# A change to a kernel

A Trainium2 kernel in raw Bass. Each change is traced through the code before it is run; then its result is given, and at the end why.

## The inputs

From the reference program:

~~~python
D_MODEL = 1024
BATCH = 1
SEQ = 512
DEPTH = 1
HEAD_DIM = 64
NSA_HEADS = 8
NSA_KV_HEADS = 2
NSA_REP = NSA_HEADS // NSA_KV_HEADS
CMP_LEN = 32
CMP_STRIDE = 16
CMP_HID = 256
SEL_LEN = 64
SEL_TOPN = 16
WINDOW = 512
SEL_FORCE = 1e4
MLA_HEADS = 8
Q_LORA = 256
KV_LORA = 128
QK_NOPE = 64
QK_ROPE = 32
V_DIM = 64
ROPE_THETA = 10000.0
N_BUCKETS = 32
MAX_DISTANCE = 2048
PEER_HEADS = 8
PEER_NKEYS = 128
PEER_EXPERTS = PEER_NKEYS * PEER_NKEYS
PEER_QDIM = 256
PEER_TOPK = 16
PEER_CHUNK = 128
Q_BLOCK = 128
EPS = 1e-6
NEG = -1e30
NSA_WIDTH = NSA_HEADS * HEAD_DIM
MLA_WIDTH = MLA_HEADS * V_DIM
KV_WIDTH = NSA_KV_HEADS * HEAD_DIM
IN_SIZES = (NSA_WIDTH,) + (KV_WIDTH,) * 6 + (3 * NSA_HEADS, Q_LORA, KV_LORA, QK_ROPE)
IN_TOTAL = NSA_WIDTH + 6 * KV_WIDTH + 3 * NSA_HEADS + Q_LORA + KV_LORA + QK_ROPE
kernel_name = "hymba_nsa_mla_peer_block"
_drawn_inputs = setup_inputs
def setup_inputs(seed: int = 0) -> dict:
    key = jax.random.key(seed)
    k = jax.random.split(key, 26)
    L = DEPTH
    def nrm(kk, shape, scale):
        return jax.random.normal(kk, shape, jnp.float32) * scale
    def gain(kk, shape):
        return 1.0 + 0.05 * jax.random.normal(kk, shape, jnp.float32)
    positions = (jnp.arange(SEQ, dtype=jnp.int32)[None, :]
                 + jax.random.randint(k[1], (BATCH, 1), 0, 4096, dtype=jnp.int32))
    return {
        "x": nrm(k[0], (BATCH, SEQ, D_MODEL), 1.0),
        "positions": positions,
        "norm1_g": gain(k[2], (L, D_MODEL)),
        "w_in": nrm(k[3], (L, D_MODEL, IN_TOTAL), D_MODEL ** -0.5),
        "cmp_pos": nrm(k[4], (L, CMP_LEN, HEAD_DIM), 0.1),
        "cmp_k_w1": nrm(k[5], (L, CMP_LEN * HEAD_DIM, CMP_HID), (CMP_LEN * HEAD_DIM) ** -0.5),
        "cmp_k_w2": nrm(k[6], (L, CMP_HID, HEAD_DIM), CMP_HID ** -0.5),
        "cmp_v_w1": nrm(k[7], (L, CMP_LEN * HEAD_DIM, CMP_HID), (CMP_LEN * HEAD_DIM) ** -0.5),
        "cmp_v_w2": nrm(k[8], (L, CMP_HID, HEAD_DIM), CMP_HID ** -0.5),
        "t5_bias": nrm(k[9], (N_BUCKETS, NSA_HEADS), 0.5),
        "q_norm_g": gain(k[10], (L, Q_LORA)),
        "w_q_up": nrm(k[11], (L, Q_LORA, MLA_HEADS * (QK_NOPE + QK_ROPE)), Q_LORA ** -0.5),
        "kv_norm_g": gain(k[12], (L, KV_LORA)),
        "w_kv_up": nrm(k[13], (L, KV_LORA, MLA_HEADS * (QK_NOPE + V_DIM)), KV_LORA ** -0.5),
        "grp_norm_nsa": gain(k[14], (L, NSA_WIDTH)),
        "grp_norm_mla": gain(k[15], (L, MLA_WIDTH)),
        "w_out": nrm(k[16], (L, NSA_WIDTH + MLA_WIDTH, D_MODEL), (NSA_WIDTH + MLA_WIDTH) ** -0.5),
        "norm2_g": gain(k[17], (L, D_MODEL)),
        "peer_wq": nrm(k[18], (L, D_MODEL, PEER_HEADS * PEER_QDIM), D_MODEL ** -0.5),
        "peer_keys1": nrm(k[19], (L, PEER_NKEYS, PEER_QDIM // 2), (PEER_QDIM // 2) ** -0.5),
        "peer_keys2": nrm(k[20], (L, PEER_NKEYS, PEER_QDIM // 2), (PEER_QDIM // 2) ** -0.5),
        "peer_u": nrm(k[21], (L, PEER_EXPERTS, D_MODEL), D_MODEL ** -0.5),
        "peer_v": nrm(k[22], (L, PEER_EXPERTS, D_MODEL), PEER_HEADS ** -0.5),
        "final_g": gain(k[23], (D_MODEL,)),
    }
def setup_inputs(seed=0):
    import zlib
    import numpy as np
    out = dict(_drawn_inputs(seed))
    spreads = {}
    factors = {}
    for name, (base, spread) in spreads.items():
        noise = np.random.default_rng([zlib.crc32(name.encode()), seed]).standard_normal(out[name].shape)
        drawn = base * np.exp(spread * noise) if base else spread * noise
        out[name] = jnp.asarray(drawn.astype(out[name].dtype))
    for name, factor in factors.items():
        out[name] = (out[name] * factor).astype(out[name].dtype)
    return out
~~~

## The kernel

This version passes the check below. Parts that the changes do not touch are left out, as marked.

~~~python
from contextlib import ExitStack
import numpy as np
import concourse.bass as bass
from concourse import mybir
F32 = mybir.dt.float32
F32R = mybir.dt.float32r
BF16 = mybir.dt.bfloat16
I32 = mybir.dt.int32
U32 = mybir.dt.uint32
ALU = mybir.AluOpType
ACT = mybir.ActivationFunctionType
X = mybir.AxisListType.X
P = 128
D = 1024
S = 512
QT = S // P
KD = D // P
DH = 64
HEADS = 8
GROUPS = 2
NSA_W = HEADS * DH
CMP_LEN, CMP_STRIDE, CMP_HID = 32, 16, 256
N_CMP = (S - CMP_LEN) // CMP_STRIDE + 1
# ... lines 24 to 30 left out
EPS = 1e-6
NEG = -1e30
BUCKETS = 32
R_CQ, R_CKV, R_VS, R_VW, R_KR, R_G = 0, 256, 384, 512, 640, 672
ROW_W = 696
C_KC, C_VC, C_KS, C_KW, C_Q = 0, 1, 2, 3, 4
# ... lines 37 to 50 left out
class Region:
    def __init__(self, nc, start, end):
        self.nc, self.at, self.end = nc, start, end
    def take(self, name, shape, dt=F32):
        size = int(np.prod(shape[1:])) * (2 if dt == BF16 else 4)
        tensor = self.nc.alloc_sbuf_tensor_at(name, shape, dt, offset=self.at)
        self.at += (size + 31) // 32 * 32
        assert self.at <= self.end, (name, self.at, self.end)
        return tensor
def project(nc, io, m, psum):
    with ExitStack() as ctx:
        sb = m.scratch().take
        def sem(name):
            return ctx.enter_context(nc.semaphore(name))
        xn = m.late().take("xn", [P, QT, D])
# ... lines 66 to 70 left out
        pairs = m.mla_values().take("pairs", [P, 2, GROUPS, S])
# ... lines 72 to 83 left out
        stat = sb("stat", [P, 4, 4])
        lat = sb("lat", [P, QT, 384])
        junk = sb("junk", [P, D])
# ... lines 87 to 99 left out
        neg_ok, eye_ok, ones_ok = sem("neg_ok"), sem("eye_ok"), sem("ones_ok")
        block = ctx.enter_context(nc.Block())
# ... lines 102 to 307 left out
def latents(nc, io, m, psum):
    with ExitStack() as ctx:
        sb = m.scratch().take
        def sem(name):
            return ctx.enter_context(nc.semaphore(name))
# ... lines 313 to 326 left out
        block = ctx.enter_context(nc.Block())
        @block.scalar
        def _(act):
            for t in range(QT):
                act.wait_ge(up_mm, t + 1)
                for b in range(2):
                    act.activation(qf[:, t, 4 * b:4 * b + 4, :].rearrange("p h d -> p (h d)"),
                                   psum[:, 4 * (t % 2) + b, 0:4 * QK], ACT.Copy).then_inc(upq_ok, 1)
            act.activation(m.gate[:, :, :], m.rows[:, :, R_G:ROW_W], ACT.Exp, scale=-1.0).then_inc(gate_e, 1)
            act.wait_ge(red_ok, 1)
            act.activation(trig[:, :, :, :].rearrange("p c t d -> p (c t d)"),
                           red[:, :, :].rearrange("p c n -> p (c n)"), ACT.Sin).then_inc(trig_ok, 1)
            for u in range(0, 2 * HEADS, 2):
                act.wait_ge(qkT_mm, u + 1)
                act.activation(m.qmT[:, u // 2, :], psum[0:QK, u % 8, :], ACT.Copy).then_inc(qkT_a, 1)
        @block.vector
        def _(dve):
            chain = [0]
            def link(ins):
                chain[0] += 1
                ins.then_inc(step, 1)
                dve.wait_ge(step, chain[0])
# ... lines 349 to 357 left out
            src = ang[:, :, :].rearrange("p t d -> p (t d)").unsqueeze(1).to_broadcast([P, 2, QT * HALF])
            for c in (TWO_PI_HI, TWO_PI_MID, TWO_PI_LO):
                link(dve.scalar_tensor_tensor(out=red[:, :, :], in0=turns[:, :, :], scalar=-c, in1=src,
                                              op0=ALU.mult, op1=ALU.add))
                src = red[:, :, :]
# ... lines 363 to 375 left out
            for n, (xx, tt) in enumerate(((k1, cos), (k2, sin), (k1, sin), (k2, cos))):
                dve.tensor_tensor(kpart[:, n], xx, tt, ALU.mult).then_inc(step, 1)
# ... lines 378 to 385 left out
            for t in range(QT):
# ... lines 387 to 389 left out
                for n, (xx, tt) in enumerate(((q1, cos_t), (q2, sin_t), (q1, sin_t), (q2, cos_t))):
                    dve.tensor_tensor(part[:, n, t], xx, tt, ALU.mult).then_inc(step, 1)
                    chain[0] += 1
            dve.wait_ge(step, chain[0])
            for t in range(QT):
                dve.tensor_tensor(qf[:, t, :, NOPE:NOPE + HALF], part[:, 0, t], part[:, 1, t], ALU.subtract
                                  ).then_inc(q_rot, 1)
                dve.tensor_tensor(qf[:, t, :, NOPE + HALF:QK], part[:, 2, t], part[:, 3, t], ALU.add).then_inc(q_rot, 1)
# ... lines 398 to 401 left out
        def _(pe):
# ... lines 403 to 416 left out
            pe.wait_ge(k_rot, QT)
            pe.wait_ge(q_rot, 2 * QT)
            for u in range(2 * HEADS):
                if u >= 8:
                    pe.wait_ge(qkT_a if u % 2 == 0 else qkT_v, (u - 8) // 2 + 1)
                for t in range(QT):
                    mm = pe.transpose(psum[0:QK, u % 8, t * P:(t + 1) * P], (qf if u % 2 == 0 else kf)[:, t, u // 2, :],
# ... lines 424 to 439 stand in the diff
            return ctx.enter_context(nc.semaphore(name))
# ... lines 441 to 468 stand in the diff
                i, b, h = units[u]
                if u >= S_N:
                    pe.wait_ge(s_in, u - S_N + 1)
                bank, q = psum[:, S_BANK + u % S_N, :], slice(i * P, (i + 1) * P)
                if b == 0:
                    r = slice(h * DH, (h + 1) * DH)
                    for n in range(4):
                        mm = pe.matmul(bank[:, n * N_CMP:(n + 1) * N_CMP], m.qT[r, n, q], m.kcT[r, :],
                                       start=True, stop=True)
                elif b < 3:
                    r = slice(h // 4 * DH, (h // 4 + 1) * DH)
                    mm = pe.matmul(bank[:, 0:(i + 1) * P], m.qT[r, h % 4, q], m.kT[r, b - 1, 0:(i + 1) * P],
                                   start=True, stop=True)
                else:
                    mm = pe.matmul(bank[:, 0:(i + 1) * P], m.qmT[:, h, q], m.kmT[:, h, 0:(i + 1) * P],
                                   start=True, stop=True)
# ... lines 485 to 491 stand in the diff
                    if b == 0:
# ... lines 493 to 523 stand in the diff
                if 2 <= s < n_units + 2:
                    turn(s - 2)
                if s >= 3:
# ... lines 527 to 533 stand in the diff
                    if s >= 3:
                        act.wait_ge(t_mm, s - 2)
                    if b == 0:
                        act.activation(pr[:, s % 3, 0:4 * N_CMP], sc[:, s % 3, 0:4 * N_CMP], ACT.Exp).then_inc(e_ok, 1)
# ... lines 538 to 546 stand in the diff
            def link(ins):
# ... lines 548 to 574 stand in the diff
                    if s >= 3:
                        dve.wait_ge(e_ok, s - 2)
                    bank, w = psum[:, S_BANK + s % S_N, :], (i + 1) * P
                    j0 = S - w
                    if b == 0:
                        out = sc[:, s % 3, 0:4 * N_CMP].rearrange("p (h n) -> p h n", h=4)
                        c0 = S - P + CMP_LEN - 1 - i * P
                        bias = m.bias[:, 4 * h:4 * h + 4, c0:c0 + (N_CMP - 1) * CMP_STRIDE + 1:CMP_STRIDE]
                        link(dve.tensor_tensor(out, bank[:, 0:4 * N_CMP].rearrange("p (h n) -> p h n", h=4), bias,
                                               ALU.add))
                        link(dve.tensor_reduce(top[:, s, :], out, X, ALU.max))
                        dve.tensor_tensor(out, out, top[:, s, :].unsqueeze(2).to_broadcast([P, 4, N_CMP]),
                                          ALU.subtract).then_inc(s_in, 1)
                    elif b < 3:
                        dve.tensor_tensor_reduce(sc[:, s % 3, 0:w], bank[:, 0:w], m.bias[:, h, j0:S], -1.0, 3.0e38,
                                                 ALU.add, ALU.min, top[:, s, 0:1]).then_inc(s_in, 1)
# ... lines 591 to 722 stand in the diff
    for k in range(KD):
        for w, x in ((w_hi, x_hi), (w_hi, x_lo), (w_lo, x_hi)):
            mm = pe.matmul(bank, w[:, k, :], x[:, k, :], start=(i == 0), stop=(i == n - 1))
            i += 1
    return mm
def peer_scores(nc, io, m, psum):
    with ExitStack() as ctx:
        sb = m.scratch().take
        def sem(name):
            return ctx.enter_context(nc.semaphore(name))
        raw = sb("wq_raw", [P, 2, KD, P])
        hi = sb("wq_hi", [P, 2, KD, P], F32R)
        lo = sb("wq_lo", [P, 2, KD, P], F32R)
# ... lines 736 to 739 left out
        hi_ok, lo_ok, q_mm, q_ok, s_mm, s_ok = (
            sem("wqhi_ok"), sem("wqlo_ok"), sem("pq_mm"), sem("pq_ok"), sem("ps_mm"), sem("ps_ok"))
        block = ctx.enter_context(nc.Block())
        rounds = PH
        @block.sync
        def _(sp):
            sp.dma_start(keys[:, :, :], io.keysT).then_inc(keys_in, 16)
            for c in range(2):
                sp.dma_start(raw[:, c], io.wq[c]).then_inc(raw_in[c], 16)
            with sp.Fori(1, rounds) as h:
                for c in range(2):
                    sp.wait_ge(lo_ok, 2 * h - 1 + c)
                    sp.dma_start(raw[:, c], io.wq[bass.ds(2 * h + c, 1)].rearrange("o p k n -> p (o k) n")
                                 ).then_inc(raw_in[c], 16)
        @block.scalar
        def _(act):
            def split(h, c):
                act.wait_ge(raw_in[c], 16 * h + 16)
                act.activation(hi[:, c].rearrange("p k n -> p (k n)"), raw[:, c].rearrange("p k n -> p (k n)"),
                               ACT.Copy).then_inc(hi_ok, 1)
            split(0, 0)
            split(0, 1)
            def queries(h, c):
                act.wait_ge(q_mm, 2 * h + 1 + c)
                act.activation(qp[:, c, :], psum[:, c, :], ACT.Copy).then_inc(q_ok, 1)
# ... lines 765 to 771 left out
        def _(dve):
            def split(h, c):
                dve.wait_ge(hi_ok, 2 * h + 1 + c)
                dve.tensor_tensor(lo[:, c].rearrange("p k n -> p (k n)"), raw[:, c].rearrange("p k n -> p (k n)"),
                                  hi[:, c].rearrange("p k n -> p (k n)").bitcast(F32), ALU.subtract).then_inc(lo_ok, 1)
# ... lines 777 to 792 left out
        def _(pe):
# ... lines 794 to 818 left out
def experts(nc, io, m, psum):
    with ExitStack() as ctx:
        sb = m.scratch().take
        def sem(name):
            return ctx.enter_context(nc.semaphore(name))
        raw = sb("u_raw", [P, 2, KD, P])
        hi = sb("u_hi", [P, 2, KD, P], F32R)
        lo = sb("u_lo", [P, 2, KD, P], F32R)
# ... lines 827 to 829 left out
        hi_ok, lo_ok, a_mm, a_ok = sem("uhi_ok"), sem("ulo_ok"), sem("a_mm"), sem("a_ok")
# ... lines 831 to 833 left out
        hot_ok, is1_ok, w_mm, w_ok, w_out = sem("hot_ok"), sem("is1_ok"), sem("w_mm"), sem("w_ok"), [sem("w_out0"), sem("w_out1")]
        iota_ok = sem("iota_ok")
        block = ctx.enter_context(nc.Block())
# ... lines 837 to 845 left out
        def _(sp):
# ... lines 847 to 882 left out
        def _(pool):
            pool.iota(m.iota[:, :], pattern=[[1, P]], base=0, channel_multiplier=0,
                      allow_small_or_imprecise_dtypes=True).then_inc(iota_ok, 1)
            pool.iota(m.iota4[:, :, :], pattern=[[1, P], [0, QUAD]], base=0, channel_multiplier=0,
                      allow_small_or_imprecise_dtypes=True).then_inc(iota_ok, 1)
        @block.scalar
        def _(act):
            def split(r, c):
                act.wait_ge(raw_in[c], 16 * r + 16)
                act.activation(hi[:, c].rearrange("p k n -> p (k n)"), raw[:, c].rearrange("p k n -> p (k n)"),
                               ACT.Copy).then_inc(hi_ok, 1)
# ... lines 894 to 938 left out
        def _(dve):
            def split(r, c):
                dve.wait_ge(hi_ok, 2 * r + 1 + c)
                dve.tensor_tensor(lo[:, c].rearrange("p k n -> p (k n)"), raw[:, c].rearrange("p k n -> p (k n)"),
                                  hi[:, c].rearrange("p k n -> p (k n)").bitcast(F32), ALU.subtract).then_inc(lo_ok, 1)
            STEPS = 14
            low = -3.0e38
            def route(r):
                n = [0]
                def link(ins, before_max=False):
                    n[0] += 1
                    ins.then_inc(r_step, 1)
                    dve.wait_ge(r_step, r * STEPS + n[0])
                    if before_max:
                        dve.memset(m.pause[:, :], 0.0)
# ... lines 954 to 977 left out
                for c in range(2):
                    ins = dve.tensor_tensor(m.pick[:, c], m.rcf[:, c, :].unsqueeze(2).to_broadcast([P, TOPK, TOPK]),
                                            m.iota[:, 0:TOPK].unsqueeze(1).to_broadcast([P, TOPK, TOPK]), ALU.is_equal)
                link(ins)
                for c in range(2):
                    ins = dve.tensor_tensor(m.pick[:, c], m.pick[:, c],
# ... lines 984 to 1021 left out
            def hots(r, n, first=False):
# ... lines 1023 to 1031 left out
                for g in range(3):
                    ins = dve.tensor_tensor(m.hot1[:, n % 2, g], m.is1[:, n % 2], row(m.slot_gate[:, g]), ALU.mult)
# ... lines 1034 to 1083 left out
def combine(nc, io, m, psum):
    with ExitStack() as ctx:
        sb = m.scratch().take
        def sem(name):
            return ctx.enter_context(nc.semaphore(name))
        raw, x2, fg = m.v_raw, m.x2_back, m.final_gain
        hi = sb("v_hi", [P, 2, D], F32R)
        lo = sb("v_lo", [P, 2, D], F32R)
# ... lines 1092 to 1097 left out
        junk = early.take("fjunk", [P, D])
        stat = early.take("fstat", [P, 4, QT])
# ... lines 1100 to 1102 left out
        vhi_ok, vlo_ok, wa_ok, wahi_ok, walo_ok, o_mm = (
# ... lines 1104 to 1106 left out
        block = ctx.enter_context(nc.Block())
        @block.sync
        def _(sp):
# ... lines 1110 to 1135 left out
        def _(pool):
# ... lines 1137 to 1155 left out
        def _(act):
            def split(r, c, first=False):
                act.wait_ge(v_in[c], 16 * r + 16)
                if not first:
                    act.wait_ge(o_mm, 2 * r - 1 + c)
                act.activation(hi[:, c, :], raw[:, c, :], ACT.Copy).then_inc(vhi_ok, 1)
                act.wait_ge(wa_ok, 2 * r + 1 + c)
                act.activation(wa_hi[:, c, :], wa[:, c, :], ACT.Copy).then_inc(wahi_ok, 1)
# ... lines 1164 to 1176 left out
        def _(dve):
            def split(r, c, first=False):
                dve.wait_ge(ag_in[c], 32 * r + 32)
                if not first:
                    dve.wait_ge(walo_ok, 2 * r - 1 + c)
                    dve.wait_ge(wahi_ok, 2 * r - 1 + c)
                dve.tensor_tensor(wa[:, c, :], acts[:, c, :], gates[:, c, :], ALU.mult).then_inc(wa_ok, 1)
                dve.wait_ge(vhi_ok, 2 * r + 1 + c)
                dve.tensor_tensor(lo[:, c, :], raw[:, c, :], hi[:, c, :].bitcast(F32), ALU.subtract).then_inc(vlo_ok, 1)
                dve.wait_ge(wahi_ok, 2 * r + 1 + c)
                dve.tensor_tensor(wa_lo[:, c, :], wa[:, c, :], wa_hi[:, c, :].bitcast(F32), ALU.subtract
                                  ).then_inc(walo_ok, 1)
# ... lines 1189 to 1208 left out
        def _(pe):
            def tile(r, c, first=False, last=False):
                pe.wait_ge(vlo_ok, 2 * r + 1 + c)
                pe.wait_ge(walo_ok, 2 * r + 1 + c)
                for t in range(QT):
                    ts = slice(t * P, (t + 1) * P)
                    for b in range(2):
                        bs = slice(b * S, (b + 1) * S)
# ... lines 1217 to 1219 left out
                mm.then_inc(o_mm, 1)
# ... lines 1221 to 1227 left out
def hymba_peer_layer(nc, io, until=6):
    KB = 1024
    m = Memory()
    base = (nc.sbuf_base + 63) // 64 * 64
    end = nc.sbuf_usable_end
    shared = base + 1 * KB
    late = shared + 32 * KB
    rows = late + 16 * KB
    rest = rows + 16 * KB
    top = Region(nc, base, shared)
    m.eye = top.take("eye", [P, P])
    m.iota = top.take("iota", [P, P])
    m.early = lambda: Region(nc, shared, late)
    m.late = lambda: Region(nc, late, rows)
# ... lines 1242 to 1244 left out
    m.seen = kept.take("seen", [P, 1])
    m.bias = kept.take("bias", [P, HEADS, BIAS_W])
    m.rows = kept.take("rows", [P, QT, ROW_W])
# ... lines 1248 to 1250 left out
    m.vc = kept.take("vc", [N_CMP, GROUPS * DH])
    m.gate = kept.take("gate", [P, QT, 3 * HEADS])
    m.lstat = kept.take("lstat", [P, 3, 2 * QT])
    m.lsum = kept.take("lsum", [P, QT])
    m.inv = kept.take("inv", [P, HALF])
    m.pos = kept.take("pos", [P, QT], I32)
    values_at = kept.at
    m.mla_values = lambda: Region(nc, values_at, values_at + 8 * KB)
    m.vm = kept.take("vm", [P, QT, HEADS * DH])
    attend_free = kept.at
# ... lines 1261 to 1268 stand in the diff
            return m
        early = m.early()
# ... lines 1271 to 1285 stand in the diff
        m.dense = Region(nc, late, end).take("dense", [P, 2, NKEYS, CHUNK])
        after = late + 2 * NKEYS * CHUNK * 4
        before = Region(nc, late, after)
        m.ps = before.take("peer_s", [P, QT * PH * 2, NKEYS])
        m.cur = before.take("cur", [P, 2, NKEYS])
        m.cur2 = before.take("cur2", [P, 2, NKEYS])
        m.best = before.take("best", [P, 2, TOPK])
        m.where = before.take("where", [P, 2, TOPK], U32)
# ... lines 1294 to 1303 left out
        m.scratch = lambda: Region(nc, after, end)
# ... lines 1305 to 1321 left out
        m.v_in = [own.enter_context(nc.semaphore("v_in0")), own.enter_context(nc.semaphore("v_in1"))]
        m.x2_in = own.enter_context(nc.semaphore("x2_in"))
        m.scratch = lambda: Region(nc, slots.at, end)
# ... lines 1325 to 1327 left out
        m.scratch = lambda: Region(nc, ahead.at, late + NKEYS * CHUNK * 4)
# ... lines 1329 to 1338 left out
def layout(inputs):
# ... lines 1340 to 1347 left out
    q, kc, vc, ks, vs, kw, vw, gates, cq, ckv, kr = cuts
    q = q.reshape(D, GROUPS, HEADS // GROUPS, DH).transpose(0, 2, 1, 3).reshape(D, NSA_W)
    kv_up = a["w_kv_up"][0].reshape(KV_LORA, HEADS, 2, NOPE).transpose(0, 2, 1, 3).reshape(KV_LORA, -1)
    pairs = a["cmp_pos"][0].reshape(LP, P).T
# ... lines 1352 to 1368 left out
        "w_out": tiles(a["w_out"][0]),
# ... lines 1370 to 1376 left out
class Dram:
    def __init__(self, nc, arrays):
# ... lines 1379 to 1381 left out
        def scratch(name, shape):
# ... lines 1383 to 1398 left out
        self.grp_gain = given("grp_gain")
        self.w_out = given("w_out")
        self.g2 = given("g2")
# ... lines 1402 to 1408 left out
        self.x2 = scratch("x2", (S, D))
# ... lines 1410 to 1420 left out
~~~

## The check

Each version is built for the chip and then run in the instruction-level simulator with its race detector on. The run must end, and the outputs must be finite and agree with the reference within bounds. A version can fail by a data race, a semaphore race, a deadlock, NaN or inf, wrong values, a read of memory that it has not written, or a refusal by the build. The simulator fills memory that was never written with NaN and refuses most reads of bytes that still belong to an earlier tile. The race detector takes semaphore waits and drains, with what follows from them, as order. Queue order serves between TensorE's matmuls and transposes, except in the row-tile case below; on another engine it does not order a compute instruction's write after an earlier compute instruction's read, whatever the distance. It also counts as data races, when nothing orders them, two engines on one PSUM bank and 32-partition quadrant, reads included; two matmuls from different row tiles of one tiling mode into one bank and quadrant; and two Pool instructions in which different Q7 cores both read or both write the same 16 partitions, the cores being counted from each operand's start partition. A wait on an engine's compute instruction covers its earlier compute instructions. Most reads of SBUF or PSUM bytes last written under another tensor's name are refused, padding included.

## Change 1, to the kernel above

~~~diff
--- before.py
+++ after.py
@@ -424,16 +424,14 @@
                                       m.eye[:, :])
                 mm.then_inc(qkT_mm, 1)
 def attend(nc, io, m, psum):
-    units = []
-    for i in range(QT):
-        units += [(i, 0, g) for g in range(GROUPS)]
-        units += [(i, b, (n % 2) * 4 + n // 2) for b in (1, 2) for n in range(HEADS)]
-        units += [(i, 3, h) for h in range(HEADS)]
-    last = {}
-    for u, (i, b, _) in enumerate(units):
-        last[(i, b)] = u
-    branches = [(i, b) for i in range(QT) for b in range(4)]
+    kinds = [(0, g) for g in range(GROUPS)]
+    kinds += [(b, h) for h in range(HEADS) for b in (1, 2)]
+    kinds += [(3, h) for h in range(HEADS)]
+    pairs = [(i, QT - 1 - i) for i in range(QT // 2)]
+    units = [(i, b, h) for pair in pairs for b, h in kinds for i in pair]
     n_units = len(units)
+    outs = [(i, c) for pair in pairs for c in range(2) for i in pair]
+    finish = [max(u for u, (ui, b, _) in enumerate(units) if ui == i and (b == 3) == (c == 1)) for i, c in outs]
     with ExitStack() as ctx:
         sb = m.scratch().take
         def sem(name):
@@ -441,28 +439,52 @@
         sc = sb("sc", [P, 3, S])
         pr = sb("pr", [P, 3, S])
         prT = sb("prT", [P, 3, S])
+        cprT = sb("cprT", [N_CMP, 2, GROUPS, S])
         top = sb("top", [P, n_units, 4])
-        sums = sb("sums", [P, QT, 4, HEADS])
-        fac = sb("fac", [P, QT, 4, HEADS])
-        tmp = sb("tmp", [P, NSA_W])
-        s_mm, s_in, e_ok, c_step = sem("s_mm"), sem("s_in"), sem("e_ok"), sem("c_step")
-        t_mm, t_v, t_a, o_mm, o_in = sem("t_mm"), sem("t_v"), sem("t_a"), sem("o_mm"), sem("o_in")
+        sums = sb("sums", [P, n_units, 4])
+        fac = sb("fac", [P, n_units, 4])
+        scale = sb("scale", [P, 3, P])
+        og = sb("og", [P, 2, S])
+        sq = sb("sq", [P, 2, S])
+        sq2 = sb("sq2", [P, S // 2])
+        s_mm, s_in, e_ok, c_step, d_ok = sem("s_mm"), sem("s_in"), sem("e_ok"), sem("c_step"), sem("d_ok")
+        t_mm, t_v, t_a, v_mm = sem("t_mm"), sem("t_v"), sem("t_a"), sem("v_mm")
+        og_ok, sq_ok, half_ok, ssq_ok, ohi_ok, olo_ok = (
+            sem("og_ok"), sem("sq_ok"), sem("half_ok"), sem("ssq_ok"), sem("ohi_ok"), sem("olo_ok"))
+        seen_ok = sem("seen_ok")
         block = ctx.enter_context(nc.Block())
         S_BANK, T_BANK, O_BANK = 0, 3, 5
-        S_N, T_N, O_N = 3, 2, 2
+        S_N, T_N, O_N = 3, 2, 3
+        def valued(u):
+            return sum(b != 0 for _, b, _ in units[:u + 1])
+        def by_vector(u):
+            return u % 4 in (0, 3)
         def copied(eng, u):
-            eng.wait_ge(t_v if u % 2 == 0 else t_a, u // 2 + 1)
+            n = sum(by_vector(v) == by_vector(u) for v in range(u + 1))
+            eng.wait_ge(t_v if by_vector(u) else t_a, n)
         def copy_out(eng, u):
-            i, b, _ = units[u]
+            i, b, g = units[u]
             eng.wait_ge(t_mm, u + 1)
-            if u >= 3:
-                eng.wait_ge(o_mm, u - 2)
-            rows, w = (N_CMP, S) if b == 0 else (P, (i + 1) * P)
-            src, dst = psum[0:rows, T_BANK + u % T_N, 0:w], prT[0:rows, u % 3, 0:w]
-            if u % 2 == 0:
+            if b == 0:
+                rows, w, dst = N_CMP, S, cprT[:, u % 2, g, :]
+                if u >= n_units // 2:
+                    eng.wait_ge(v_mm, valued(finish[1]))
+            else:
+                rows, w = P, (i + 1) * P
+                dst = prT[:, u % 3, 0:w]
+                if u >= 3 and units[u - 3][1]:
+                    eng.wait_ge(v_mm, valued(u - 3))
+            src = psum[0:rows, T_BANK + u % T_N, 0:w]
+            if by_vector(u):
                 nc.vector.tensor_copy(dst, src).then_inc(t_v, 1)
             else:
                 nc.scalar.activation(dst, src, ACT.Copy).then_inc(t_a, 1)
+        @block.sync
+        def _(sp):
+            sp.dma_start(m.gain[:, 0, :], io.grp_gain).then_inc(m.gain_in, 16)
+            sp.dma_start(m.gain[:, 1, :], io.g2).then_inc(m.gain_in, 16)
+            for k in range(2):
+                sp.dma_start(m.wo_raw[:, k, :], io.w_out[:, k, :]).then_inc(m.wo_in[k], 16)
         @block.tensor
         def _(pe):
             def scores(u):
@@ -485,7 +507,7 @@
                 mm.then_inc(s_mm, 1)
             def turn(u):
                 i, b, _ = units[u]
-                pe.wait_ge(e_ok, u + 1)
+                pe.wait_ge(d_ok, u + 1)
                 if u >= T_N:
                     copied(pe, u - T_N)
                 for n in range(4 if b == 0 else i + 1):
@@ -493,31 +515,32 @@
                         mm = pe.transpose(psum[0:N_CMP, T_BANK + u % T_N, n * P:(n + 1) * P],
                                           pr[:, u % 3, n * N_CMP:(n + 1) * N_CMP], m.eye[:, :])
                     else:
-                        mm = pe.transpose(psum[:, T_BANK + u % T_N, n * P:(n + 1) * P],
-                                          pr[:, u % 3, n * P:(n + 1) * P], m.eye[:, :])
+                        mm = pe.matmul(psum[:, T_BANK + u % T_N, n * P:(n + 1) * P],
+                                       pr[:, u % 3, n * P:(n + 1) * P], scale[:, u % 3, :], start=True, stop=True)
                 mm.then_inc(t_mm, 1)
             def values(u):
                 i, b, h = units[u]
                 copied(pe, u)
-                bi = branches.index((i, b))
-                if bi >= O_N:
-                    pe.wait_ge(o_in, bi - O_N + 1)
-                bank = psum[:, O_BANK + bi % O_N, :]
                 if b == 0:
-                    for n in range(4):
-                        hh = h * 4 + n
-                        mm = pe.matmul(bank[:, hh * DH:(hh + 1) * DH], prT[0:N_CMP, u % 3, n * P:(n + 1) * P],
-                                       m.vc[:, h * DH:(h + 1) * DH], start=True, stop=True)
-                else:
-                    for n in range(i + 1):
-                        if b < 3:
-                            lo = (R_VS, R_VW)[b - 1] + h // 4 * DH
-                            v = m.rows[:, n, lo:lo + DH]
-                        else:
-                            v = m.vm[:, n, h * DH:(h + 1) * DH]
-                        mm = pe.matmul(bank[:, h * DH:(h + 1) * DH], prT[:, u % 3, n * P:(n + 1) * P], v,
-                                       start=(n == 0), stop=(n == i))
-                mm.then_inc(o_mm, 1)
+                    return
+                o = outs.index((i, int(b == 3)))
+                if o >= O_N:
+                    pe.wait_ge(og_ok, o - O_N + 1)
+                    pe.wait_ge(sq_ok, o - O_N + 1)
+                out = psum[h % 2 * DH:(h % 2 + 1) * DH, O_BANK + o % O_N, h // 2 * P:(h // 2 + 1) * P]
+                if b == 1:
+                    g = h // 4
+                    pe.matmul(out, m.vc[:, g * DH:(g + 1) * DH], cprT[:, u % 2, g, h % 4 * P:(h % 4 + 1) * P],
+                              start=True, stop=False)
+                for n in range(i + 1):
+                    if b < 3:
+                        lo = (R_VS, R_VW)[b - 1] + h // 4 * DH
+                        v = m.rows[:, n, lo:lo + DH]
+                    else:
+                        v = m.vm[:, n, h * DH:(h + 1) * DH]
+                    mm = pe.matmul(out, v, prT[:, u % 3, n * P:(n + 1) * P],
+                                   start=(b == 3 and n == 0), stop=(b != 1 and n == i))
+                mm.then_inc(v_mm, 1)
             for s in range(n_units + 3):
                 if s < n_units:
                     scores(s)
@@ -527,7 +550,7 @@
                     values(s - 3)
         @block.scalar
         def _(act):
-            for s in range(n_units + 3):
+            for s in range(n_units + 5):
                 if s < n_units:
                     i, b, h = units[s]
                     act.wait_ge(s_in, s + 1)
@@ -538,9 +561,32 @@
                     else:
                         w = (i + 1) * P
                         act.activation(pr[:, s % 3, 0:w], sc[:, s % 3, 0:w], ACT.Exp, bias=top[:, s, 0:1], scale=-1.0,
-                                       accum_out=sums[:, i, b, h:h + 1]).then_inc(e_ok, 1)
-                if s >= 2 and s % 2 == 1 and s - 2 < n_units:
+                                       accum_out=sums[:, s, 0:1]).then_inc(e_ok, 1)
+                if 2 <= s < n_units + 2 and not by_vector(s - 2):
                     copy_out(act, s - 2)
+                if s >= 5 and s - 5 in finish:
+                    o = finish.index(s - 5)
+                    i, c = outs[o]
+                    act.wait_ge(og_ok, o + 1)
+                    if o >= 2:
+                        act.wait_ge(half_ok, o - 1)
+                    act.activation(sq[:, o % 2, :], psum[:, O_BANK + o % O_N, :], ACT.Square).then_inc(sq_ok, 1)
+                    act.activation(m.o_hi[:, 4 * c:4 * c + 4, i * P:(i + 1) * P],
+                                   og[:, o % 2, :].rearrange("p (k n) -> p k n", k=4), ACT.Copy).then_inc(ohi_ok, 1)
+        @block.gpsimd
+        def _(pool):
+            for o, (i, c) in enumerate(outs):
+                pool.wait_ge(sq_ok, o + 1)
+                if o:
+                    pool.wait_ge(ssq_ok, o)
+                pool.tensor_tensor(sq2[:, :], sq[:, o % 2, 0:S // 2], sq[:, o % 2, S // 2:S], ALU.add).then_inc(half_ok, 1)
+                pool.wait_ge(half_ok, o + 1)
+                pool.tensor_tensor(m.ssq[:, c, i * P:(i + 1) * P], sq2[:, 0:P], sq2[:, P:2 * P], ALU.add).then_inc(ssq_ok, 1)
+                pool.wait_ge(ohi_ok, o + 1)
+                pool.tensor_tensor(m.o_lo[:, 4 * c:4 * c + 4, i * P:(i + 1) * P],
+                                   og[:, o % 2, :].rearrange("p (k n) -> p k n", k=4),
+                                   m.o_hi[:, 4 * c:4 * c + 4, i * P:(i + 1) * P].bitcast(F32), ALU.subtract
+                                   ).then_inc(olo_ok, 1)
         @block.vector
         def _(dve):
             chain = [0]
@@ -548,27 +594,28 @@
                 chain[0] += 1
                 ins.then_inc(c_step, 1)
                 dve.wait_ge(c_step, chain[0])
-            def combine(bi):
-                i, b = branches[bi]
-                dve.wait_ge(e_ok, last[(i, b)] + 1)
-                f = fac[:, i, b, :]
-                link(dve.reciprocal(f, sums[:, i, b, :]))
-                if b < 3:
-                    link(dve.tensor_tensor(f, f, m.gate[:, i, :].rearrange("p (h b) -> p b h", b=3)[:, b, :], ALU.mult))
-                if b == 0 and i == 0:
-                    link(dve.tensor_scalar(f, f, m.seen[:, 0:1], None, ALU.mult))
-                dve.wait_ge(o_mm, last[(i, b)] + 1)
-                src = psum[:, O_BANK + bi % O_N, :].rearrange("p (h d) -> p h d", h=HEADS)
-                fb = f.unsqueeze(2).to_broadcast([P, HEADS, DH])
-                out = m.o[:, i, 1 if b == 3 else 0, :]
-                if b in (0, 3):
-                    dve.tensor_tensor(out.rearrange("p (h d) -> p h d", h=HEADS), src, fb, ALU.mult).then_inc(o_in, 1)
-                else:
-                    dve.tensor_tensor(tmp[:, :].rearrange("p (h d) -> p h d", h=HEADS), src, fb, ALU.mult
-                                      ).then_inc(o_in, 1)
-                    dve.wait_ge(o_in, bi + 1)
-                    link(dve.tensor_tensor(out, out, tmp[:, :], ALU.add))
-            for s in range(n_units + 4):
+            def factor(u):
+                i, b, h = units[u]
+                dve.wait_ge(e_ok, u + 1)
+                gate = m.gate[:, i, :].rearrange("p (h b) -> p b h", b=3)
+                if b == 0:
+                    p = pr[:, u % 3, 0:4 * N_CMP].rearrange("p (h n) -> p h n", h=4)
+                    link(dve.tensor_reduce(sums[:, u, :], p, X, ALU.add))
+                    link(dve.reciprocal(fac[:, u, :], sums[:, u, :]))
+                    link(dve.tensor_tensor(fac[:, u, :], fac[:, u, :], gate[:, 0, 4 * h:4 * h + 4], ALU.mult))
+                    dve.tensor_tensor(p, p, fac[:, u, :].unsqueeze(2).to_broadcast([P, 4, N_CMP]), ALU.mult
+                                      ).then_inc(d_ok, 1)
+                    return
+                link(dve.reciprocal(fac[:, u, 0:1], sums[:, u, 0:1]))
+                if u >= 3:
+                    dve.wait_ge(t_mm, u - 2)
+                dve.tensor_scalar(scale[:, u % 3, :], m.eye[:, :], fac[:, u, 0:1],
+                                  gate[:, b, h:h + 1] if b < 3 else None, ALU.mult, *([ALU.mult] if b < 3 else [])
+                                  ).then_inc(d_ok, 1)
+            gate0 = m.gate[:, 0, :].rearrange("p (h b) -> p b h", b=3)[:, 0, :]
+            dve.tensor_scalar(gate0, gate0, m.seen[:, 0:1], None, ALU.mult).then_inc(seen_ok, 1)
+            dve.wait_ge(seen_ok, 1)
+            for s in range(n_units + 5):
                 if s < n_units:
                     i, b, h = units[s]
                     dve.wait_ge(s_mm, s + 1)
@@ -591,132 +638,148 @@
                     else:
                         dve.tensor_tensor_reduce(sc[:, s % 3, 0:w], bank[:, 0:w], m.mask[:, j0:S], -MLA_SCALE, 3.0e38,
                                                  ALU.add, ALU.min, top[:, s, 0:1]).then_inc(s_in, 1)
-                if s >= 2 and s % 2 == 0 and s - 2 < n_units:
+                if 2 <= s < n_units + 2 and by_vector(s - 2):
                     copy_out(dve, s - 2)
-                if s >= 1 and s - 1 < n_units and units[s - 1][1] == 0:
-                    i, b, g = units[s - 1]
-                    dve.wait_ge(e_ok, s)
-                    link(dve.tensor_reduce(sums[:, i, 0, 4 * g:4 * g + 4],
-                                           pr[:, (s - 1) % 3, 0:4 * N_CMP].rearrange("p (h n) -> p h n", h=4),
-                                           X, ALU.add))
-                if s >= 4 and last[units[s - 4][0:2]] == s - 4:
-                    combine(branches.index(units[s - 4][0:2]))
+                if s >= 1 and s - 1 < n_units:
+                    factor(s - 1)
+                if s >= 4 and s - 4 in finish:
+                    o = finish.index(s - 4)
+                    i, c = outs[o]
+                    dve.wait_ge(v_mm, valued(s - 4))
+                    if o == 0:
+                        dve.wait_ge(m.gain_in, 32)
+                    if o >= 2:
+                        dve.wait_ge(olo_ok, o - 1)
+                    dve.tensor_tensor(og[:, o % 2, :].rearrange("p (k n) -> p k n", k=4),
+                                      psum[:, O_BANK + o % O_N, :].rearrange("p (k n) -> p k n", k=4),
+                                      m.gain[:, 0, 4 * c:4 * c + 4].unsqueeze(2).to_broadcast([P, 4, P]), ALU.mult
+                                      ).then_inc(og_ok, 1)
 def output(nc, io, m, psum):
     with ExitStack() as ctx:
         sb = m.scratch().take
         def sem(name):
             return ctx.enter_context(nc.semaphore(name))
-        w_out = sb("w_out", [P, KD, D])
-        oT = sb("oT", [P, KD, S])
-        h2T = sb("h2T", [P, KD, S])
-        gain = sb("gain", [P, 2, KD])
+        w_hi = sb("wo_hi", [P, KD, D], F32R)
+        w_lo = sb("wo_lo", [P, KD, D], F32R)
+        ones = sb("ones", [P, 1])
         stat = sb("ostat", [P, 4, 2 * QT])
         stat2 = sb("ostat2", [P, 4, QT])
-        junk = sb("ojunk", [P, 2, D])
-        xn = m.o
-        wo_in, gain_in = sem("wo_in"), sem("gain_in")
-        g_sq, g_var, g_std, g_rs, on_ok, oT_mm, oT_a, oT_v = (
-            sem("g_sq"), sem("g_var"), sem("g_std"), sem("g_rs"), sem("on_ok"), sem("oT_mm"), sem("oT_a"), sem("oT_v"))
+        scale = sb("oscale", [P, QT, P])
+        junk = sb("ojunk", [P, D])
+        wh_ok, wl_ok = sem("wh_ok"), sem("wl_ok")
+        ones_ok, g_mm, g_var, g_std, g_rs = sem("o_ones"), sem("g_mm"), sem("g_var"), sem("g_std"), sem("g_rs")
         y_mm, y_ok, x2_out = sem("y_mm"), sem("y_ok"), sem("x2_out")
-        y_sq, y_var, y_std, y_rs, yn_ok, yT_mm, h2_a, h2_v, hi_ok, lo_ok = (
-            sem("y_sq"), sem("y_var"), sem("y_std"), sem("y_rs"), sem("yn_ok"), sem("yT_mm"), sem("h2_a"), sem("h2_v"),
-            sem("hi_ok"), sem("lo_ok"))
+        y_sq, y_var, y_std, y_rs, y_dg, yT_mm, hi_ok, lo_ok = (
+            sem("y_sq"), sem("y_var"), sem("y_std"), sem("y_rs"), sem("y_dg"), sem("yT_mm"), sem("hi_ok"), sem("lo_ok"))
         block = ctx.enter_context(nc.Block())
+        banks = [(t, b) for t in range(QT) for b in range(2)]
         @block.sync
         def _(sp):
-            sp.dma_start(w_out[:, :, :], io.w_out).then_inc(wo_in, 16)
-            sp.dma_start(gain[:, 0, :], io.grp_gain).then_inc(gain_in, 16)
-            sp.dma_start(gain[:, 1, :], io.g2).then_inc(gain_in, 16)
-            sp.wait_ge(y_ok, 2 * QT)
-            sp.dma_start(io.x2.rearrange("(t p) d -> p t d", p=P), m.x[:, :, :]).then_inc(x2_out, 16)
-            sp.wait_ge(x2_out, 16)
+            for k in range(2, KD):
+                sp.wait_ge(wl_ok, k - 1)
+                sp.dma_start(m.wo_raw[:, k % 2, :], io.w_out[:, k, :]).then_inc(m.wo_in[k % 2], 16)
+            for t in range(QT):
+                sp.wait_ge(y_ok, 2 * QT + 2 * t + 2)
+                sp.dma_start(io.x2.rearrange("(t p) d -> t p d", p=P)[t], m.x[:, t, :]).then_inc(x2_out, 16)
+            sp.wait_ge(x2_out, 16 * QT)
+        @block.gpsimd
+        def _(pool):
+            pool.memset(ones[:, :], 1.0).then_inc(ones_ok, 1)
         @block.scalar
         def _(act):
-            for t in range(QT):
-                for b in range(2):
-                    if t + b:
-                        act.wait_ge(g_sq, 2 * t + b)
-                    act.activation(junk[:, 0, 0:NSA_W], m.o[:, t, b, :], ACT.Square,
-                                   accum_out=stat[:, 0, 2 * t + b:2 * t + b + 1]).then_inc(g_sq, 1)
+            def split(k):
+                act.wait_ge(m.wo_in[k % 2], 16 * (k // 2 + 1))
+                act.activation(w_hi[:, k, :], m.wo_raw[:, k % 2, :], ACT.Copy).then_inc(wh_ok, 1)
+            split(0)
+            split(1)
             act.wait_ge(g_var, 1)
             act.activation(stat[:, 2, :], stat[:, 1, :], ACT.Sqrt).then_inc(g_std, 1)
-            act.wait_ge(gain_in, 32)
-            act.wait_ge(oT_mm, 1)
-            for k in range(0, KD, 2):
-                act.activation(oT[:, k, :], psum[:, k, :], ACT.Copy, scale=gain[:, 0, k:k + 1]).then_inc(oT_a, 1)
-            for t in range(QT):
-                act.wait_ge(y_ok, 2 * t + 2)
+            for k in range(2, KD):
+                split(k)
+            for t in range(QT):
+                act.wait_ge(y_ok, 2 * QT + 2 * t + 2)
                 if t:
                     act.wait_ge(y_sq, t)
-                act.activation(junk[:, 1, :], m.x[:, t, :], ACT.Square, accum_out=stat2[:, 0, t:t + 1]).then_inc(y_sq, 1)
-            act.wait_ge(y_var, 1)
-            act.activation(stat2[:, 2, :], stat2[:, 1, :], ACT.Sqrt).then_inc(y_std, 1)
-            act.wait_ge(yT_mm, 1)
-            for k in range(0, KD, 2):
-                act.activation(h2T[:, k, :], psum[:, k, :], ACT.Copy, scale=gain[:, 1, k:k + 1]).then_inc(h2_a, 1)
+                act.activation(junk[:, :], m.x[:, t, :], ACT.Square, accum_out=stat2[:, 0, t:t + 1]).then_inc(y_sq, 1)
+                act.wait_ge(y_var, t + 1)
+                act.activation(stat2[:, 2, t:t + 1], stat2[:, 1, t:t + 1], ACT.Sqrt).then_inc(y_std, 1)
             for k in range(KD):
-                act.wait_ge(h2_a if k % 2 == 0 else h2_v, k // 2 + 1)
-                act.activation(m.h_hi[:, k, :], h2T[:, k, :], ACT.Copy).then_inc(hi_ok, 1)
+                act.wait_ge(yT_mm, k + 1)
+                act.activation(m.h_hi[:, k, :], psum[:, k, :], ACT.Copy, scale=m.gain[:, 1, k:k + 1]).then_inc(hi_ok, 1)
         @block.vector
         def _(dve):
-            dve.wait_ge(g_sq, 2 * QT)
-            dve.tensor_scalar(stat[:, 1, :], stat[:, 0, :], 1.0 / NSA_W, EPS, ALU.mult, ALU.add).then_inc(g_var, 1)
+            def split(k):
+                dve.wait_ge(wh_ok, k + 1)
+                dve.tensor_tensor(w_lo[:, k, :], m.wo_raw[:, k % 2, :], w_hi[:, k, :].bitcast(F32), ALU.subtract
+                                  ).then_inc(wl_ok, 1)
+            split(0)
+            dve.wait_ge(g_mm, 1)
+            dve.tensor_scalar(stat[:, 1, :], psum[:, 7, 0:2 * QT], 1.0 / NSA_W, EPS, ALU.mult, ALU.add).then_inc(g_var, 1)
+            split(1)
             dve.wait_ge(g_std, 1)
             dve.reciprocal(stat[:, 3, :], stat[:, 2, :]).then_inc(g_rs, 1)
+            for k in range(2, KD):
+                split(k)
             dve.wait_ge(g_rs, 1)
-            for t in range(QT):
-                for b in range(2):
-                    dve.tensor_scalar(m.o[:, t, b, :], m.o[:, t, b, :], stat[:, 3, 2 * t + b:2 * t + b + 1], None,
-                                      ALU.mult).then_inc(on_ok, 1)
-            dve.wait_ge(gain_in, 32)
-            dve.wait_ge(oT_mm, 1)
-            for k in range(1, KD, 2):
-                dve.tensor_scalar(oT[:, k, :], psum[:, k, :], gain[:, 0, k:k + 1], None, ALU.mult).then_inc(oT_v, 1)
-            for t in range(QT):
-                for b in range(2):
-                    dve.wait_ge(y_mm, 2 * t + b + 1)
+            for c in range(2):
+                for j, (t, b) in enumerate(banks):
+                    dve.wait_ge(y_mm, 2 * QT * c + j + 1)
+                    if c:
+                        dve.wait_ge(y_ok, j + 1)
                     xs = m.x[:, t, b * S:(b + 1) * S]
-                    dve.tensor_tensor(xs, psum[:, 2 * t + b, :], xs, ALU.add).then_inc(y_ok, 1)
-            dve.wait_ge(y_sq, QT)
-            dve.tensor_scalar(stat2[:, 1, :], stat2[:, 0, :], 1.0 / D, EPS, ALU.mult, ALU.add).then_inc(y_var, 1)
-            dve.wait_ge(y_std, 1)
-            dve.reciprocal(stat2[:, 3, :], stat2[:, 2, :]).then_inc(y_rs, 1)
-            dve.wait_ge(y_rs, 1)
-            for t in range(QT):
-                dve.tensor_scalar(xn[:, t, :, :].rearrange("p b n -> p (b n)"), m.x[:, t, :], stat2[:, 3, t:t + 1],
-                                  None, ALU.mult).then_inc(yn_ok, 1)
-            dve.wait_ge(yT_mm, 1)
-            for k in range(1, KD, 2):
-                dve.tensor_scalar(h2T[:, k, :], psum[:, k, :], gain[:, 1, k:k + 1], None, ALU.mult).then_inc(h2_v, 1)
+                    dve.scalar_tensor_tensor(out=xs, in0=psum[:, j, :], scalar=stat[:, 3, 2 * t + c:2 * t + c + 1],
+                                             in1=xs, op0=ALU.mult, op1=ALU.add).then_inc(y_ok, 1)
+                    if c and b:
+                        dve.wait_ge(y_sq, t + 1)
+                        dve.tensor_scalar(stat2[:, 1, t:t + 1], stat2[:, 0, t:t + 1], 1.0 / D, EPS, ALU.mult, ALU.add
+                                          ).then_inc(y_var, 1)
+                        dve.wait_ge(y_std, t + 1)
+                        dve.reciprocal(stat2[:, 3, t:t + 1], stat2[:, 2, t:t + 1]).then_inc(y_rs, 1)
+                        dve.wait_ge(y_rs, t + 1)
+                        dve.tensor_scalar(scale[:, t, :], m.eye[:, :], stat2[:, 3, t:t + 1], None, ALU.mult
+                                          ).then_inc(y_dg, 1)
             for k in range(KD):
                 dve.wait_ge(hi_ok, k + 1)
-                dve.wait_ge(h2_a if k % 2 == 0 else h2_v, k // 2 + 1)
-                dve.tensor_tensor(m.h_lo[:, k, :], h2T[:, k, :], m.h_hi[:, k, :].bitcast(F32), ALU.subtract
-                                  ).then_inc(lo_ok, 1)
+                dve.scalar_tensor_tensor(out=m.h_lo[:, k, :], in0=psum[:, k, :], scalar=m.gain[:, 1, k:k + 1],
+                                         in1=m.h_hi[:, k, :].bitcast(F32), op0=ALU.mult, op1=ALU.subtract
+                                         ).then_inc(lo_ok, 1)
         @block.tensor
         def _(pe):
-            for t in range(QT):
-                pe.wait_ge(on_ok, 2 * t + 2)
+            def product(j, k, start, stop):
+                t, b = banks[j]
+                ts, bs = slice(t * P, (t + 1) * P), slice(b * S, (b + 1) * S)
+                for n, (o, w) in enumerate(((m.o_hi, w_hi), (m.o_hi, w_lo), (m.o_lo, w_hi))):
+                    mm = pe.matmul(psum[:, j, :], o[:, k, ts], w[:, k, bs],
+                                   start=(start and n == 0), stop=(stop and n == 2), skip_group_check=True)
+                return mm
+            pe.wait_ge(ones_ok, 1)
+            for t in range(QT):
+                for c in range(2):
+                    mm = pe.matmul(psum[:, 7, 2 * t + c:2 * t + c + 1], m.ssq[:, c, t * P:(t + 1) * P], ones[:, :],
+                                   start=True, stop=True)
+            mm.then_inc(g_mm, 1)
+            for k in range(4):
+                pe.wait_ge(wl_ok, k + 1)
+                for j in range(len(banks)):
+                    if k == 0 and j == 7:
+                        pe.wait_ge(g_var, 1)
+                    mm = product(j, k, k == 0, k == 3)
+                    if k == 3:
+                        mm.then_inc(y_mm, 1)
+            pe.wait_ge(wl_ok, KD)
+            for j in range(len(banks)):
+                pe.wait_ge(y_ok, j + 1)
+                for k in range(4, KD):
+                    mm = product(j, k, k == 4, k == KD - 1)
+                mm.then_inc(y_mm, 1)
+            pe.wait_ge(y_ok, 4 * QT)
+            for t in range(QT):
+                pe.wait_ge(y_dg, t + 1)
                 for k in range(KD):
-                    mm = pe.transpose(psum[:, k, t * P:(t + 1) * P], m.o[:, t, k // 4, k % 4 * P:(k % 4 + 1) * P],
-                                      m.eye[:, :])
-            mm.then_inc(oT_mm, 1)
-            pe.wait_ge(oT_a, KD // 2)
-            pe.wait_ge(oT_v, KD // 2)
-            pe.wait_ge(wo_in, 16)
-            for t in range(QT):
-                for b in range(2):
-                    for k in range(KD):
-                        mm = pe.matmul(psum[:, 2 * t + b, :], oT[:, k, t * P:(t + 1) * P],
-                                       w_out[:, k, b * S:(b + 1) * S], start=(k == 0), stop=(k == KD - 1))
-                    mm.then_inc(y_mm, 1)
-            pe.wait_ge(y_ok, 2 * QT)
-            for t in range(QT):
-                pe.wait_ge(yn_ok, t + 1)
-                for k in range(KD):
-                    mm = pe.transpose(psum[:, k, t * P:(t + 1) * P], xn[:, t, k // 4, k % 4 * P:(k % 4 + 1) * P],
-                                      m.eye[:, :])
-            mm.then_inc(yT_mm, 1)
+                    mm = pe.matmul(psum[:, k, t * P:(t + 1) * P], m.x[:, t, k * P:(k + 1) * P], scale[:, t, :],
+                                   start=True, stop=True)
+                    if t == QT - 1:
+                        mm.then_inc(yT_mm, 1)
 def product3(pe, bank, w_hi, w_lo, x_hi, x_lo):
     n = 3 * KD
     i = 0
@@ -1261,8 +1324,16 @@
     m.wq_up = kept.take("wq_up", [P, 2, HEADS * QK])
     m.wkv_up = kept.take("wkv_up", [P, HEADS * (NOPE + DH)])
     m.latT = kept.take("latT", [P, 3, S])
+    tail = end // 32 * 32 - 29 * KB
+    last = Region(nc, tail, end)
+    m.o_lo = last.take("o_lo", [P, KD, S], F32R)
+    m.ssq = last.take("ssq", [P, 2, S])
+    m.wo_raw = last.take("wo_raw", [P, 2, D])
+    m.gain = last.take("gain", [P, 2, KD])
     with ExitStack() as own:
         psum = own.enter_context(nc.psum_tensor("psum", [P, 8, S], F32))
+        m.gain_in = own.enter_context(nc.semaphore("gain_in"))
+        m.wo_in = [own.enter_context(nc.semaphore("wo_in0")), own.enter_context(nc.semaphore("wo_in1"))]
         m.scratch = lambda: Region(nc, kept.at, end)
         project(nc, io, m, psum)
         if until < 2:
@@ -1271,15 +1342,15 @@
         m.qmT = early.take("qmT", [QK, HEADS, S])
         m.kmT = early.take("kmT", [QK, HEADS, S])
         latents(nc, io, m, psum)
-        m.scratch = lambda: Region(nc, attend_free, end)
-        m.o = m.late().take("o", [P, QT, 2, NSA_W])
+        m.scratch = lambda: Region(nc, attend_free, tail)
+        m.o_hi = m.late().take("o_hi", [P, KD, S], F32R)
         attend(nc, io, m, psum)
         if until < 3:
             return m
         parts = m.early()
         m.h_hi = parts.take("h_hi", [P, KD, S], F32R)
         m.h_lo = parts.take("h_lo", [P, KD, S], F32R)
-        m.scratch = lambda: Region(nc, rest, end)
+        m.scratch = lambda: Region(nc, rest, tail)
         output(nc, io, m, psum)
         if until < 4:
             return m
~~~

### Trace

1. The diff, hunk by hunk.
 - Attend head: `units` is reordered by query-tile pairs (0,3), (1,2). `outs` and `finish` are new.
 - Attend buffers: `cprT`, `scale`, `og`, `sq`, `sq2` are new. `O_N` goes to 3 (banks 5, 6, 7). `copy_out` splits by `by_vector`. SP prefetches `m.gain` and `m.wo_raw`.
 - Tensor: `turn` becomes a matmul by a scaled diagonal. `values` writes transposed output and puts compressed and b=1, 2 into one sum.
 - Scalar, Pool: square, hi part, low part and `m.ssq`.
 - Vector: `factor` replaces `combine`, and `og` is written from PSUM.
 - `output`: rewritten around hi/lo weights, late normalisation and diagonal transposes.
 - Driver: a 29 KB tail region, outer semaphores, `m.o_hi` in place of `m.o`.

2. Counts. `kinds` has 2+16+8=26 entries, so units = 104. `outs` = (0,0),(3,0),(0,1),(3,1),(1,0),(2,0),(1,1),(2,1). `finish` = 34, 35, 50, 51, 86, 87, 102, 103. Vector and Scalar run to s=108. The last `og` falls at s=107 and the last square at s=108, so both are reached.

3. Is `cprT` addressed consistently? Within a pair the first tile always has even u (52 is even too), so `u % 2` names the tile. Units 0 to 3 fill (0,g0), (1,g0), (0,g1), (1,g1). At u=52 the copy waits `v_mm` for valued(35)=32, the last b=1 or 2 value, so the reuse is ordered.

4. Does `prT` lose a guard where `units[u - 3][1]` is 0? For u=56, slot 2 was last read by values(50), PE trip 53. The copy waits `t_mm` >= 57, set in PE trip 58. TensorE matmuls complete in program order, and a wait covers the earlier ones. The skipped wait costs nothing.

5. `pr` and `scale` slots. Exp(s) waits `t_mm >= s - 2`, i.e. turn(s-3), which itself waited `d_ok`. `scale` waits `t_mm` u-2 before rewriting u%3. The in-place b=0 multiply follows linked reduce, reciprocal and gate steps. `fac` and `sums` have one row per unit. The pointer scalar `fac` is read only after `link` waits; the needed same-engine semaphore is present.

6. Value of the turn: `pr` block stationary, diagonal moving, gives out[key,q] = pr[q,key]*s[q]. That is the transpose with 1/sum and gate applied. Tile 0's compressed gate is multiplied by `m.seen` first, with `seen_ok` waited.

7. Could `start` flags destroy a partial sum? The Trainium skill's PSUM page says `first_mm` clears bits over the whole 2 KiB bank in the written quadrants. In tile 0's bank: (b1,h) starts with `m.vc`, its row matmuls accumulate, then (b2,h) closes. Tile 3's units between go to another bank. Head h+1 starts only afterwards, and finished columns keep their data. The flags hold. K=31 and K=128 both start at row 0 and are not two row tiles of one mode.

8. O banks. o=3 reuses bank 5 and waits `og_ok`, `sq_ok` >= 1. Those come at Vector s=38 and Scalar s=39, while values(37) is PE s=40. o=7 reuses bank 6 and waits for 5: Vector s=90, Scalar s=91, before values(89) at PE s=92. Scalar reads the bank only after `og_ok`, so the two readers never meet. No cycle appears here.

9. Steady-trip deadlock check at s: scores(s) needs s_in(s-3). turn(s-2) needs `d_ok` from Vector trip s-1. That factor needs exp(s-2), and its own `t_mm` target is turn(s-5). Vector's copy(s-2) needs PE's turn in trip s, which precedes values(s-3); values(s-3) needs a copy from trip s-1. All arrows point backwards.

10. `by_vector` counts: u=0 vector, 1 and 2 scalar, 3 and 4 vector. `copied` counts the same class through u, matching the issue order of each engine. T bank u%2 waits copied(u-2).

11. `og`, `sq`, `sq2` reuse: `og` waits `olo_ok` o-1, and `olo` waited `ohi_ok`, so both readers are done. `sq` waits `half_ok` o-1. Pool waits `ssq_ok` o before rewriting `sq2` and `half_ok` before reading it. All Pool operands are in SBUF, as they must be since Pool has no PSUM access, and here they start at partition 0.

12. Layout: head h lands at partitions (h%2)*64, column block h//2, so feature = (h//2)*128+(h%2)*64+d. This matches the old k blocks and `gain[:, 0, 4c+k]`. The squares are taken before gain, so the norm is unchanged.

13. Space. Tail: 16384+4096+8192+64 = 28736 of 29696 bytes. Attend scratch is 42368 bytes; `BIAS_W` and `kept` lines are left out, so its total cannot be formed. Output: 65536 for the weights plus about 7 KB, from `rest`. `m.o_hi` is exactly 16 KB in late, as `m.o` was. Output scratch overlays dead kept tensors.

14. Weight stream: DMA k waits `wl_ok` k-1, meaning split(k-2) has finished and its DMA landed. Each semaphore has one DMA in flight. `gain_in` 32 is waited by Vector in attend.

15. Output PE: eight one-column sums go to bank 7, then `g_mm`. Vector reads bank 7 while products go to banks 0 to 6; j=7 waits `g_var`. Vector's split(0) precedes its `g_mm` wait and split(1) follows it, so PE's `wl_ok` 1 and 2 both arrive. `product` opens each bank once at k=0 and again at k=4, after `y_ok` j+1.

16. Vector adds psum*rs[2t+c]+x with one PSUM input, legal. `y_mm` targets are 1 to 8 and 9 to 16. Scalar squares row t after `y_ok` 8+2t+2, and Vector waits `y_sq`, then `y_std`, `y_rs`. PE waits `y_ok` 16 before refilling the banks. At t=3 `yT_mm` marks bank k; Scalar writes `h_hi`, and Vector reads the bank after `hi_ok`. No bank conflict.

17. Could names clash? Tensor "ones" is new in output, and project has `ones_ok` with its allocation lines left out. Nothing printed shows a duplicate.

18. Weighing. No printed line leaves an access unordered or a value wrong. The riskiest new access is the shared accumulation of compressed, selected and window values in one bank, closed by the (1,h),(2,h) order with `start=(b == 3 and n == 0)`. Remaining doubt: hidden space, names and hi/lo precision. A pass is the forecast.

Verdict before the run: it passes the check (chance of passing: 80 in 100).

### Result

The version passed the check.

## Why change 1 passed

A near version failed with a data race:

~~~text
PsumBankConflict: PSUM bank conflict (core 0): Activation READ(psum) and the earlier DVE READ(psum) both use PSUM bank 5, partitions 0-31, and nothing orders them: the earlier instruction is DVE instruction #205 and engine Activation is only synchronized with DVE instructions through #202.
Prior Instruction I-2852 : DVE TensorTensor wait:S[gain_in]>=32 out=[dt.float32@og_874_set:[[1024, 128], [1, 512]]] in=[dt.float32@psum_set+2560:[[4096, 128], [1, 512]], dt.float32@gain_72_set:[[16, 128], [1, 4], [0, 128]]] op=AluOpType.mult  update:S[og_ok]++1
[cut]
~~~

From that version to this one (the hunks that bear on the fault; 7 others are left out):

~~~diff
--- before.py
+++ after.py
@@ -560,16 +563,13 @@
                         act.activation(pr[:, s % 3, 0:w], sc[:, s % 3, 0:w], ACT.Exp, bias=top[:, s, 0:1], scale=-1.0,
                                        accum_out=sums[:, s, 0:1]).then_inc(e_ok, 1)
-                if s >= 2 and s % 2 == 1 and s - 2 < n_units:
+                if 2 <= s < n_units + 2 and not by_vector(s - 2):
                     copy_out(act, s - 2)
-                if s >= 4 and s - 4 in finish:
-                    o = finish.index(s - 4)
-                    act.wait_ge(v_mm, valued(s - 4))
+                if s >= 5 and s - 5 in finish:
+                    o = finish.index(s - 5)
+                    i, c = outs[o]
+                    act.wait_ge(og_ok, o + 1)
                     if o >= 2:
                         act.wait_ge(half_ok, o - 1)
                     act.activation(sq[:, o % 2, :], psum[:, O_BANK + o % O_N, :], ACT.Square).then_inc(sq_ok, 1)
-                if s >= 5 and s - 5 in finish:
-                    o = finish.index(s - 5)
-                    act.wait_ge(og_ok, o + 1)
-                    i, c = outs[o]
                     act.activation(m.o_hi[:, 4 * c:4 * c + 4, i * P:(i + 1) * P],
                                    og[:, o % 2, :].rearrange("p (k n) -> p k n", k=4), ACT.Copy).then_inc(ohi_ok, 1)
~~~

The easiest place to break was the finished output bank, which both Vector and Scalar read: Vector scales it into `og`, Scalar squares it into `sq`. In the near version, Scalar's Square waited on `act.wait_ge(v_mm, valued(s - 4))` (and, only from o = 2 on, on Pool's `half_ok`), the same TensorE event as Vector's `dve.wait_ge(v_mm, valued(s - 4))`, so nothing ordered the two readers. The message shows this: DVE's I-2852, with `wait:S[gain_in]>=32`, reads `psum_set+2560`, which is 5 × 512, bank 5. That is the `og` product at o = 0. Activation was synchronized only through DVE #202, not #205. The second instruction is cut off, but the message calls it an Activation read of bank 5, and in `attend` Scalar's only other PSUM reads, in `copy_out`, take banks 3 and 4: it is the Square.

Now `act.wait_ge(og_ok, o + 1)` stands before the Square under `s - 5 in finish`, and `og_ok` is incremented by Vector's read itself. TensorE reopens the bank only after `og_ok` and `sq_ok` reach `o - O_N + 1`, which closes the other side.

The rule that two engines on one bank and quadrant conflict, reads included, comes from the check and the message. The Trainium skill's PSUM page agrees: ScalarE-read with VectorE-read raised the collision on 20 of 20 executes. The near version on a chip: not run.

The trace in hindsight. The forecast was right. Step 8 decided it: "Scalar reads the bank only after `og_ok`, so the two readers never meet." Its counts hold on recount (o = 3: Vector s = 38, Scalar s = 39, PE s = 40; o = 7: 90, 91, 92).

Step 13 says output needs "about 7 KB" beyond the weights; the printed tensors take 32 + 128 + 64 + 2,048 + 4,096 = 6,368 bytes, about 6.2 KB. Its 28,736 and 42,368 bytes are right. Step 18 ranked the shared accumulation as riskiest; the near failure lay in the access step 8 had closed.

Step 13's overlay of "dead kept tensors" and step 17's names rested partly on left-out lines. The pass settles space, names and precision for this check.

To carry over. When Vector and Scalar both read one quadrant of a finished PSUM bank, check that one is ordered after the other's own read, as by a wait on that read or on a later compute instruction of that engine: a shared wait on the TensorE result orders neither reader against the other.
